# A change to a kernel

A Trainium2 kernel in Tile for eight cores. Each change is traced through the code before it is run; then its result is given, and at the end why.

## The inputs

From the reference program:

~~~python
D_MODEL = 2048
BATCH = 1
SEQ = 512
DEPTH = 1
BRANCH_W = D_MODEL // 2
HEAD_DIM = 128
N_HEADS_A = BRANCH_W // HEAD_DIM
DH_A = HEAD_DIM // 2
DV_A = HEAD_DIM
N_HEADS_B = BRANCH_W // HEAD_DIM
N_KV_B = N_HEADS_B // 4
GROUP_B = N_HEADS_B // N_KV_B
DH_B = HEAD_DIM
ROPE_THETA = 10000.0
GRID_W = 64
Q_BLOCK = 128
EPS = 1e-6
COL_SIZES = (
    N_HEADS_A * 2 * DH_A,
    N_HEADS_A * 2 * DH_A,
    N_HEADS_A * DV_A,
    BRANCH_W,
    N_HEADS_B * DH_B,
    N_KV_B * DH_B,
    N_KV_B * DH_B,
    BRANCH_W,
    D_MODEL,
    D_MODEL,
)
COL_TOTAL = int(sum(COL_SIZES))
SPLIT_POINTS = tuple(int(c) for c in np.cumsum(COL_SIZES)[:-1])
kernel_name = "hybrid_gated_diffattn_axialgqa_block"
_drawn_inputs = setup_float32
def setup_float32(seed: int = 0) -> dict:
    key = jax.random.key(0)
    ks = jax.random.split(key, 16)
    f32 = jnp.float32
    x = jax.random.normal(ks[0], (BATCH, SEQ, D_MODEL), f32)
    norm_g = 1.0 + 0.01 * jax.random.normal(ks[1], (DEPTH, D_MODEL), f32)
    w_in = jax.random.normal(ks[2], (DEPTH, D_MODEL, COL_TOTAL), f32) * D_MODEL ** -0.5
    lambda_q1 = 0.1 * jax.random.normal(ks[3], (DEPTH, DH_A), f32)
    lambda_k1 = 0.1 * jax.random.normal(ks[4], (DEPTH, DH_A), f32)
    lambda_q2 = 0.1 * jax.random.normal(ks[5], (DEPTH, DH_A), f32)
    lambda_k2 = 0.1 * jax.random.normal(ks[6], (DEPTH, DH_A), f32)
    subln_g = 1.0 + 0.01 * jax.random.normal(ks[7], (DEPTH, DV_A), f32)
    q_norm_g = 1.0 + 0.01 * jax.random.normal(ks[8], (DEPTH, DH_B), f32)
    k_norm_g = 1.0 + 0.01 * jax.random.normal(ks[9], (DEPTH, DH_B), f32)
    w_out_a = jax.random.normal(ks[10], (DEPTH, BRANCH_W, D_MODEL), f32) * BRANCH_W ** -0.5
    w_out_b = jax.random.normal(ks[11], (DEPTH, BRANCH_W, D_MODEL), f32) * BRANCH_W ** -0.5
    w_o = jax.random.normal(ks[12], (DEPTH, D_MODEL, D_MODEL), f32) * D_MODEL ** -0.5
    final_g = 1.0 + 0.01 * jax.random.normal(ks[13], (D_MODEL,), f32)
    return {"x": x, "norm_g": norm_g, "w_in": w_in,
            "lambda_q1": lambda_q1, "lambda_k1": lambda_k1,
            "lambda_q2": lambda_q2, "lambda_k2": lambda_k2,
            "subln_g": subln_g, "q_norm_g": q_norm_g, "k_norm_g": k_norm_g,
            "w_out_a": w_out_a, "w_out_b": w_out_b, "w_o": w_o, "final_g": final_g}
def setup_float32(seed=0):
    import zlib
    import numpy as np
    out = dict(_drawn_inputs(seed))
    spreads = {}
    factors = {'norm_g': 8.0,
     'lambda_q1': 8.0,
     'lambda_k1': 5.961,
     'lambda_q2': 8.0,
     'lambda_k2': 2.728,
     'subln_g': 8.0,
     'q_norm_g': 8.0,
     'k_norm_g': 8.0,
     'final_g': 5.551}
    for name, (base, spread) in spreads.items():
        noise = np.random.default_rng([zlib.crc32(name.encode()), seed]).standard_normal(out[name].shape)
        drawn = base * np.exp(spread * noise) if base else spread * noise
        out[name] = __import__('jax').numpy.asarray(drawn.astype(out[name].dtype))
    for name, factor in factors.items():
        out[name] = (out[name] * factor).astype(out[name].dtype)
    return out
def setup_inputs():
    return {k: jnp.asarray(v).astype(jnp.bfloat16) for k, v in setup_float32(0).items()}
~~~

## The kernel

This version passes the check below. Lines that stand in the diff are not repeated here, as marked.

~~~python
import numpy as np
from concourse import mybir
import concourse.bass as bass
from concourse.masks import make_identity
BF = mybir.dt.bfloat16
F16 = mybir.dt.float16
F32 = mybir.dt.float32
I32 = mybir.dt.int32
AF = mybir.ActivationFunctionType
OP = mybir.AluOpType
AX = mybir.AxisListType
EPS = 1e-6
GROUPS = [list(range(8))]
def input_shard_spec():
    return {}
def _tables():
    inv = 1.0 / (10000.0 ** (np.arange(0, 64, 2, dtype=np.float32) / np.float32(64)))
    s = np.arange(512, dtype=np.float32)
    angs = [s[:, None] * inv, np.floor(s / 64)[:, None] * inv, (s % 64)[:, None] * inv]
    cos = np.concatenate([np.concatenate([np.cos(a), np.cos(a)], 1) for a in angs], 1)
    sin = np.concatenate([np.concatenate([-np.sin(a), np.sin(a)], 1) for a in angs], 1)
    both = np.stack([cos, sin], 1).reshape(4, 128, 2, 192).transpose(1, 2, 0, 3)
    return np.ascontiguousarray(both.reshape(128, 2 * 4 * 192)).astype(np.float16)
def kernel(tc, ins, outs):
    nc = tc.nc
    x, w = ins["x"], ins["w_in"]
    tab = nc.inline_tensor(_tables(), name="ropetab")
    out = outs[0]
    pid_sp = nc.sync.partition_id()
    o128 = nc.sync.snap(pid_sp * 128)
    o64 = nc.sync.snap(pid_sp * 64)
    o256 = nc.sync.snap(pid_sp * 256)
    g2 = nc.vector.snap((nc.vector.partition_id() // 4) * 2)
# ... lines 34 to 39 stand in the diff
            if bufs:
                kw = dict(bufs=bufs, tag=tag or name)
            return sb.tile(shape, dt, name=name, **kw)
        def acc(name, tag="f"):
# ... lines 44 to 61 stand in the diff
            y = t([128, n], F32, tagp + "_y")
            q = t([128, n], F32, tagp + "_q")
            nc.vector.tensor_scalar(v[:], src, scale, EPS, op0=OP.mult, op1=OP.add)
            nc.vector.tensor_scalar(h[:], v[:], -0.5, None, op0=OP.mult)
            nc.vector.tensor_scalar(
                y[:].bitcast(I32), v[:].bitcast(I32), 1, None, op0=OP.logical_shift_right
            )
            nc.vector.tensor_scalar(
                y[:].bitcast(I32), y[:].bitcast(I32), -1.0, float(0x5F3759DF),
                op0=OP.mult, op1=OP.add,
            )
            for it in range(2):
                nc.vector.tensor_tensor(q[:], y[:], y[:], op=OP.mult)
                nc.vector.tensor_tensor(q[:], q[:], h[:], op=OP.mult)
                nc.vector.scalar_tensor_tensor(
                    dst if it == 1 else y[:], q[:], 1.5, y[:], op0=OP.add, op1=OP.mult
                )
        xt = t([128, 4, 2048], BF, "xt", bufs=1, tag="xm")
        gn16 = t([16, 128], BF, "gn16")
        w1 = t([128, 16, 4, 128], BF, "w1", bufs=1, tag="w1")
        wkv = t([128, 16, 64], BF, "wkv")
        wz = t([128, 16, 2, 128], BF, "wz", bufs=1, tag="wz")
        wg = t([128, 16, 2, 256], BF, "wg")
        woa = t([128, 8, 256], BF, "woa")
        wob = t([128, 8, 256], BF, "wob")
        wo = t([128, 16, 256], BF, "wo")
        rt = t([128, 2, 4, 192], F16, "rt", bufs=1, tag="rt")
        lam4 = t([128, 4, 64], BF, "lam4")
        gq = t([128, 128], BF, "gq")
        gk = t([128, 128], BF, "gk")
        gs = t([128, 128], BF, "gs")
        gf = t([128, 256], BF, "gf")
        xr = x[0].rearrange("(s p) d -> p s d", p=128)
        wr = w[0].rearrange("(k p) c -> p k c", p=128)
        def load_x(c):
            nc.sync.dma_start(
                out=xt[:, :, c * 256:(c + 1) * 256], in_=xr[:, :, c * 256:(c + 1) * 256]
            )
        def load_gate(j, base, kk, n):
            ks = slice(n * kk, n * kk + n)
            nc.sync.dma_start(out=wg[:, ks, j, :], in_=wr[:, ks, bass.ds(o256 + base, 256)])
        load_x(0)
        nc.scalar.dma_start(out=gn16[:], in_=ins["norm_g"][0].rearrange("(k p) -> k p", p=128))
        load_x(1)
        for c in range(8):
            ks = slice(2 * c, 2 * c + 2)
            if c > 1:
                load_x(c)
            if c % 2 == 0:
                load_gate(0, 6656, c // 2, 4)
            for j, base in enumerate((0, 1024, 4096, 2048)):
                nc.sync.dma_start(
                    out=w1[:, ks, j, :], in_=wr[:, ks, bass.ds(o128 + base, 128)]
                )
            if c % 2 == 0:
                ks = slice(2 * c, 2 * c + 4)
                nc.sync.dma_start(out=wkv[:, ks, :], in_=wr[:, ks, bass.ds(o64 + 5120, 64)])
            if c == 4:
                nc.sync.dma_start(out=rt[:], in_=tab[:, :].rearrange("p (a s c) -> p a s c", a=2, s=4))
                for tl, n in ((gq, "q_norm_g"), (gk, "k_norm_g"), (gs, "subln_g")):
                    nc.sync.dma_start(out=tl[:], in_=ins[n][0].partition_broadcast(128))
        for j, n in enumerate(("lambda_q1", "lambda_k1", "lambda_q2", "lambda_k2")):
            nc.sync.dma_start(out=lam4[:, j, :], in_=ins[n][0].partition_broadcast(128))
        for kk in range(4):
            for j, base in enumerate((3072, 5632)):
                ks = slice(4 * kk, 4 * kk + 4)
                nc.sync.dma_start(
                    out=wz[:, ks, j, :], in_=wr[:, ks, bass.ds(o128 + base, 128)]
                )
        for kk in range(4):
            load_gate(1, 8704, kk, 4)
        for tl, n in ((woa, "w_out_a"), (wob, "w_out_b")):
            nc.sync.dma_start(
                out=tl[:],
                in_=ins[n][0].rearrange("(k p) c -> p k c", p=128)[:, :, bass.ds(o256, 256)],
            )
        for kk in range(2):
            ks = slice(8 * kk, 8 * kk + 8)
            nc.sync.dma_start(
                out=wo[:, ks, :],
                in_=ins["w_o"][0].rearrange("(k p) c -> p k c", p=128)[:, ks, bass.ds(o256, 256)],
            )
        xres = t([128, 4, 256], BF, "xres", bufs=1, tag="rt")
        nc.sync.dma_start(out=xres[:], in_=xr[:, :, bass.ds(o256, 256)])
        nc.sync.dma_start(
            out=gf[:], in_=ins["final_g"][bass.ds(o256, 256)].partition_broadcast(128)
        )
        idb = t([128, 128], BF, "idb")
        idh = t([128, 128], F16, "idh")
        onesh = t([128, 128], F16, "onesh")
        epst = t([128, 1], F32, "epst")
# ... lines 153 to 178 stand in the diff
                    gpa[c][:], wg[:, k, 0, c * 128:(c + 1) * 128], xT[:, k, :],
                    start=(k == 0), stop=(k == 15),
                )
        def proj_kv(k, s):
            nc.tensor.matmul(
                kvp[:, s * 64:(s + 1) * 64], xT[:, k, s * 128:(s + 1) * 128], wkv[:, k, :],
                start=(k == 0 and s == 0), stop=(k == 15), skip_group_check=True,
            )
        def proj(k, s):
            nc.tensor.matmul(
                qkv[s][:], xT[:, k, s * 128:(s + 1) * 128], w1[:, k].rearrange("p a b -> p (a b)"),
                start=(k == 0), stop=(k == 15),
# ... lines 191 to 221 stand in the diff
        rsqrt(rstd[:], sst[:], 4, 1.0 / 2048, "rx")
        hrstd = t([128, 4], F32, "hrstd")
        nc.vector.tensor_scalar(hrstd[:], rstd[:], 0.5, None, op0=OP.mult)
# ... lines 225 to 235 stand in the diff
        nc.vector.reduce_sum(lsum[:], lprod[:], axis=AX.X)
        lexp = t([128, 2], F32, "lexp")
        nc.scalar.activation(lexp[:], lsum[:], AF.Exp)
        nlam = t([128, 1], F32, "nlam")
        nc.vector.scalar_tensor_tensor(
            nlam[:], lexp[:, 1:2], -0.2, lexp[:, 0:1], op0=OP.add, op1=OP.subtract
        )
        tabf = t([128, 2, 4, 384], F16, "tabf")
        tabk = t([128, 2, 4, 128], F16, "tabk")
        def swapped(ap):
            return ap.rearrange("p (b h f) -> p b h f", h=2, f=32)[:, :, ::-1, :]
        def blocks(ap):
            return ap.rearrange("p (b h f) -> p b h f", h=2, f=32)
        gsw = t([128, 2, 128], BF, "gsw")
        for j, g in enumerate((gq, gk)):
            nc.gpsimd.tensor_copy(blocks(gsw[:, j, :]), swapped(g[:]))
        for a in range(2):
            nc.gpsimd.tensor_copy(
                tabf[:, a, :, 0:256].rearrange("p s (b c) -> p s b c", b=4),
                rt[:, a, :, 0:64].unsqueeze(2).to_broadcast([128, 4, 4, 64]),
            )
            for j, dst, g in ((0, tabf[:, a, :, 256:384], gq), (1, tabk[:, a], gk)):
                gg = g[:] if a == 0 else gsw[:, j, :]
                nc.gpsimd.tensor_tensor(
# ... lines 260 to 270 stand in the diff
        mallt = t([128, 2, 8, 512], BF, "mallt", bufs=1, tag="xm")
        mall = [mallt[:, h] for h in range(2)]
        fallt = t([128, 4, 8, 258], BF, "fallt")
        def send(cc, j, dst, src):
            inc = cc.remote_dma_broadcast_einops(
# ... lines 276 to 317 stand in the diff
                    nc.tensor.matmul(
# ... lines 319 to 339 stand in the diff
                    nc.tensor.matmul(
# ... lines 341 to 434 stand in the diff
                jo = t([128, 128], BF, "jo", bufs=2)
                nc.scalar.activation(jo[:], oA[:, q * 128:(q + 1) * 128], AF.Square, accum_out=so[:, q:q + 1])
            ro = t([128, 4], F32, "ro")
            ri = t([128, 4], F32, "ri")
            sn = t([128, 4], F32, "sn")
            nc.vector.reciprocal(ri[:], denA[:, :, 0])
            nc.vector.tensor_tensor(sn[:], ri[:], ri[:], op=OP.mult)
            nc.vector.tensor_tensor(sn[:], sn[:], so[:], op=OP.mult)
            rsqrt(ro[:], sn[:], 4, 1.0 / 128, "ro")
            nc.vector.tensor_tensor(ro[:], ro[:], ri[:], op=OP.mult)
# ... lines 445 to 478 stand in the diff
                for b, (wt, oall) in enumerate(((woa, oallA), (wob, oallB))):
                    y = acc(f"y{h}{b}", "fs"[b])
                    for c in range(2):
                        for k in range(8):
                            nc.tensor.matmul(
                                y[:, c * 256:(c + 1) * 256], wt[:, k, c * 128:(c + 1) * 128],
                                oall[:, k, hs], start=(k == 0), stop=(k == 7),
                            )
                    m = t([128, 2, 256], BF, f"m{b}", bufs=2)
                    nc.vector.scalar_tensor_tensor(
                        m[:], thg[:, b, :, hs], 1.0, y[:].rearrange("p (c s) -> p c s", c=2),
                        op0=OP.add, op1=OP.mult,
                    )
                    ys.append(m)
                mT = t([128, 512], BF, "mT", bufs=2)
                nc.vector.tensor_tensor(
                    mT[:], ys[0][:].rearrange("p c s -> p (c s)"), ys[1][:].rearrange("p c s -> p (c s)"), op=OP.add
                )
                send(cc, 3 + h, mall[h], mT[:])
            ots = t([128, 2, 8, 256], BF, "ots", bufs=1, tag="wz")
            for s in range(4):
                h, sl = s // 2, s % 2
                yo = acc(f"yo{s}")
                for k in range(16):
                    lo = (k % 2) * 256 + sl * 128
                    nc.tensor.matmul(
                        yo[:, 0:256], mall[h][:, k // 2, lo:lo + 128],
                        wo[:, k, :], start=(k == 0), stop=(k == 15),
                    )
                fin = t([128, 258], BF, "fin", bufs=2)
                xn = t([128, 256], F32, "xn", bufs=2)
                nc.vector.scalar_tensor_tensor(
                    xn[:], yo[:, 0:256], 0.5, xres[:, s, :], op0=OP.mult, op1=OP.add
                )
                jf = t([128, 256], BF, "jf", bufs=2)
                fsq = t([128, 1], F32, "fsq", bufs=2)
                nc.scalar.activation(jf[:], xn[:], AF.Square, accum_out=fsq[:])
                nc.vector.tensor_tensor(fin[:, 0:256], xn[:], gf[:], op=OP.mult)
                nc.vector.tensor_copy(fin[:, 256:257], fsq[:])
                nc.vector.tensor_tensor(fin[:, 257:258], fsq[:], fin[:, 256:257], op=OP.subtract)
                fall = fallt[:, s]
                send(cc, 5 + s, fall, fin[:])
                fs = t([128, 1], F32, f"fs{s}")
                nc.vector.reduce_sum(fs[:], fall[:, :, 256:258], axis=AX.XY)
                fr = t([128, 1], F32, f"fr{s}")
                nc.scalar.activation(fr[:], fs[:], AF.Sqrt, bias=epst[:], scale=1.0 / 2048)
                nc.vector.reciprocal(fr[:], fr[:])
                ot = ots[:, s % 2]
                nc.vector.tensor_scalar(ot, fall[:, :, 0:256], fr[:], None, op0=OP.mult)
                nc.sync.dma_start(
                    out=out[0, s * 128:(s + 1) * 128, :], in_=ot.rearrange("p r c -> p (r c)")
                )
~~~

## The check

Each version is built for the chip and then run in the instruction-level simulator with its race detector on. The run must end, and the outputs must be finite and agree with the reference within bounds. A version can fail by a data race, a semaphore race, a deadlock, NaN or inf, wrong values, a read of memory that it has not written, or a refusal by the build. The simulator fills memory that was never written with NaN and refuses most reads of bytes that still belong to an earlier tile. Tile gives a tile its slot at its first write; tiles of one tag take their slots in the order in which the code first writes them, while other ready work may be reordered; a deadlock over slots is found when the kernel is built.

## Change 1, to the kernel above

~~~diff
--- before.py
+++ after.py
@@ -34,6 +34,7 @@
     with (
         tc.sbuf_pool(name="sb", bufs=1) as sb,
         tc.psum_pool(name="ps", bufs=1) as ps,
+        tc.manual_schedule(engines={mybir.EngineType.PE}),
     ):
         def t(shape, dt, name, bufs=None, tag=None):
             kw = {}
@@ -44,18 +45,10 @@
             return ps.tile([128, 512], F32, name=name, tag=tag, bufs=2)
         def po(name, shape=(128, 512)):
             return ps.tile(list(shape), F32, name=name, tag="o", bufs=2)
-        halves = []
         turn = [0]
-        def tp_bank(tag):
-            b = ps.tile([128, 2, 4, 128], BF, name="tpb_" + tag, tag=tag, bufs=1)
-            halves.extend([b[:, 0], b[:, 1]])
-        def tp(dt, name):
-            h = halves[turn[0] % len(halves)]
+        def bank(name):
             turn[0] += 1
-            return h if dt == BF else h.bitcast(dt)
-        tp_bank("tp")
-        def kv_bank(name):
-            return ps.tile([128, 512], F32, name=name, tag="kv", bufs=1)
+            return ps.tile([128, 512], F32, name=name, tag=("tp", "kv")[turn[0] % 2], bufs=1)
         def rsqrt(dst, src, n, scale, tagp):
             v = t([128, n], F32, tagp + "_v")
             h = t([128, n], F32, tagp + "_h")
@@ -153,26 +146,33 @@
         nc.vector.memset(epst[:], EPS)
         warm = t([128, 512], BF, "warm", bufs=1, tag="junk")
         nc.vector.memset(warm[:], 0.0)
-        wp = kv_bank("wp")
-        for i in range(9):
+        wp = bank("wp")
+        for i in range(8):
             nc.tensor.matmul(wp[:], warm[:, 0:128], warm[:], start=True, stop=True)
         make_identity(nc, idb[:])
         nc.vector.tensor_copy(idh[:], idb[:])
         nc.vector.memset(onesh[:], 1.0)
-        gT_ps = tp(BF, "gT_ps")
-        nc.tensor.transpose(gT_ps[:, 0, 0:16], gn16[:], idb[0:16, 0:16])
+        xpb = bank("xpb")[:].bitcast(BF).rearrange("p (h s c) -> p h s c", h=2, s=4)
+        nc.tensor.transpose(xpb[:, 1, 3, 0:16], gn16[:], idb[0:16, 0:16])
         gT = t([128, 16], F32, "gT")
-        nc.vector.tensor_copy(gT[:], gT_ps[:, 0, 0:16])
+        nc.vector.tensor_copy(gT[:], xpb[:, 1, 3, 0:16])
         xT = t([128, 16, 512], F16, "xT")
         qkv = [acc(f"qkv{s}", "sf"[s % 2]) for s in range(4)]
-        kvp = kv_bank("kvp")
+        kvp = bank("kvp")
         gpa = [po(f"gpa{c}") for c in range(2)]
+        junk = t([128, 512], BF, "junk", bufs=1, tag="junk")
+        ss = t([128, 4, 4], F32, "ss")
         def xpose(k):
-            p = tp(BF, f"xp{k}")
-            for s in range(4):
-                nc.tensor.transpose(p[:, s, :], xt[:, s, k * 128:(k + 1) * 128], idb[:])
-            src = p.rearrange("p a b -> p (a b)")
+            for s in range(4):
+                nc.tensor.transpose(xpb[:, k % 2, s, :], xt[:, s, k * 128:(k + 1) * 128], idb[:])
+            src = xpb[:, k % 2].rearrange("p a b -> p (a b)")
             nc.vector.tensor_scalar(xT[:, k, :], src, gT[:, k:k + 1], None, op0=OP.mult)
+            if k % 4 == 3:
+                for s in range(4):
+                    nc.scalar.activation(
+                        junk[:], xt[:, s, (k - 3) * 128:(k + 1) * 128], AF.Square,
+                        accum_out=ss[:, s, k // 4:k // 4 + 1],
+                    )
         def proj_gate(k):
             for c in range(2):
                 nc.tensor.matmul(
@@ -191,31 +191,18 @@
             )
         TAIL = 12
         xpose(0)
+        xpose(1)
+        done = 2
         for k in range(TAIL):
-            xpose(k + 1)
             proj_gate(k)
             for s in range(4):
                 proj(k, s)
             for s in range(4):
                 proj_kv(k, s)
-        for k in range(TAIL, 16):
-            if k < 15:
-                xpose(k + 1)
-            for s in range(4):
-                proj_kv(k, s)
-        for s in range(4):
-            for k in range(TAIL, 16):
-                proj(k, s)
-        for k in range(TAIL, 16):
-            proj_gate(k)
-        junk = t([128, 512], BF, "junk", bufs=1, tag="junk")
-        ss = t([128, 4, 4], F32, "ss")
-        for h in range(4):
-            for s in range(4):
-                nc.scalar.activation(
-                    junk[:], xt[:, s, h * 512:(h + 1) * 512], AF.Square,
-                    accum_out=ss[:, s, h:h + 1],
-                )
+            for _ in range(2 if k >= 8 else 1):
+                if done < 16:
+                    xpose(done)
+                    done += 1
         sst = t([128, 4], F32, "sst")
         nc.vector.reduce_sum(sst[:], ss[:], axis=AX.X)
         rstd = t([128, 4], F32, "rstd")
@@ -225,11 +212,6 @@
         dgr = t([128, 4, 128], F16, "dgr")
         for s in range(4):
             nc.vector.tensor_scalar(dgr[:, s, :], idh[:], rstd[:, s:s + 1], None, op0=OP.mult)
-        rbp = kv_bank("rbp")
-        for s in range(4):
-            nc.tensor.matmul(rbp[:, s * 128:(s + 1) * 128], onesh[:], dgr[:, s, :], start=True, stop=True)
-        rbc = t([128, 512], F32, "rbc")
-        nc.scalar.copy(rbc[:], rbp[:])
         lprod = t([128, 2, 64], F32, "lprod")
         nc.vector.tensor_tensor(lprod[:], lam4[:, 0::2, :], lam4[:, 1::2, :], op=OP.mult)
         lsum = t([128, 2], F32, "lsum")
@@ -260,11 +242,6 @@
                     dst, rt[:, a, :, 64:192], gg.unsqueeze(1).to_broadcast([128, 4, 128]), op=OP.mult
                 )
         kvm = t([128, 256], F16, "kvm")
-        nc.vector.tensor_tensor(
-            kvm[:].rearrange("p (s c) -> p s c", s=4),
-            kvp[:, 0:256].rearrange("p (s c) -> p s c", s=4),
-            rstd[:].unsqueeze(2).to_broadcast([128, 4, 64]), op=OP.mult,
-        )
         kvall = t([128, 8, 256], F16, "kvall")
         oallA = t([128, 8, 512], BF, "oallA")
         oallB = t([128, 8, 512], BF, "oallB")
@@ -276,42 +253,52 @@
                 dst, src, remote_sem=cc.sems[j], repeat="R p f -> S p R f"
             )
             cc.wait_inc(cc.sems[j], inc, acquire=[dst])
-        tp_bank("kv")
         X = t([128, 4, 512], F16, "X")
         R = t([128, 4, 384], F16, "R")
         qTA = t([128, 512], F16, "qTA")
         kTA = t([128, 512], F16, "kTA")
         qTB = t([128, 512], F16, "qTB")
-        ssq = t([128, 4], F32, "ssq")
+        kTB = t([128, 512], F16, "kTB")
+        ssqk = t([128, 8], F32, "ssqk")
+        rqk = t([128, 8], F32, "rqk")
         scq = t([128, 4], F32, "scq")
         ZA = t([128, 4, 128], BF, "ZA")
         ZB = t([128, 4, 128], BF, "ZB")
         thg = t([128, 2, 2, 512], BF, "thg")
-        def rope():
-            for s in range(4):
-                nc.scalar.activation(X[:, s, :], qkv[s][:], AF.Copy, scale=rstd[:, s:s + 1])
-                t1 = t([128, 384], F16, "t1", bufs=2)
-                t2 = t([128, 384], F16, "t2", bufs=2)
-                nc.vector.tensor_tensor(t1[:], X[:, s, 0:384], tabf[:, 0, s, :], op=OP.mult)
-                nc.vector.tensor_tensor(
-                    blocks(t2[:]), swapped(X[:, s, 0:384]), blocks(tabf[:, 1, s, :]), op=OP.mult
-                )
-                nc.vector.tensor_tensor(R[:, s, :], t1[:], t2[:], op=OP.add)
-            for j, dst in ((1, kTA), (0, qTA), (2, qTB)):
-                p = tp(F16, f"rT{j}")
-                for s in range(4):
-                    nc.tensor.transpose(p[:, s, :], R[:, s, j * 128:(j + 1) * 128], idh[:])
-                nc.scalar.activation(
-                    dst[:], p.rearrange("p a b -> p (a b)"), AF.Copy,
-                    scale=0.125 if j == 0 else 1.0,
-                )
-        def qnorm():
-            for s in range(4):
-                jq = t([128, 128], F16, "jq", bufs=2)
-                nc.scalar.activation(jq[:], X[:, s, 256:384], AF.Square, accum_out=ssq[:, s:s + 1])
-            rsqrt(scq[:], ssq[:], 4, 1.0 / 128, "rq")
-            nc.vector.tensor_scalar(scq[:], scq[:], 128.0 ** -0.5, None, op0=OP.mult)
-        def zgates():
+        rbc = t([128, 512], F16, "rbc")
+        ga16 = t([128, 2, 512], F16, "ga16")
+        def rope(s):
+            nc.scalar.activation(X[:, s, :], qkv[s][:], AF.Copy, scale=rstd[:, s:s + 1])
+            t1 = t([128, 384], F16, "t1", bufs=2)
+            t2 = t([128, 384], F16, "t2", bufs=2)
+            nc.vector.tensor_tensor(t1[:], X[:, s, 0:384], tabf[:, 0, s, :], op=OP.mult)
+            nc.vector.tensor_tensor(
+                blocks(t2[:]), swapped(X[:, s, 0:384]), blocks(tabf[:, 1, s, :]), op=OP.mult
+            )
+            nc.vector.tensor_tensor(R[:, s, :], t1[:], t2[:], op=OP.add)
+        def halves(b, dt=F16):
+            return b[:].bitcast(dt).rearrange("p (h s c) -> p h s c", h=2, s=4)
+        def rope_T(s):
+            for j in range(3):
+                nc.tensor.transpose(rT[j][:, s, :], R[:, s, j * 128:(j + 1) * 128], idh[:])
+        def flat(ap):
+            return ap.rearrange("p a b -> p (a b)")
+        def z_post(s, zp):
+            th_z = t([128, 256], F32, "th_z", bufs=2)
+            nc.scalar.activation(th_z[:], zp[:, 0:256], AF.Tanh, scale=hrstd[:, s:s + 1])
+            zs = t([128, 256], F32, "zs", bufs=2)
+            nc.vector.scalar_tensor_tensor(
+                zs[:], th_z[:], 1.0, zp[:, 0:256], op0=OP.add, op1=OP.mult
+            )
+            nc.gpsimd.tensor_scalar(ZB[:, s, :], zs[:, 128:256], hrstd[:, s:s + 1], None, op0=OP.mult)
+            za = t([128, 128], F32, "za", bufs=2)
+            nc.gpsimd.tensor_scalar(za[:], zs[:, 0:128], hrstd[:, s:s + 1], 0.8, op0=OP.mult, op1=OP.mult)
+            nc.gpsimd.tensor_tensor(ZA[:, s, :], za[:], gs[:], op=OP.mult)
+        def gate_act(b, c, src):
+            gt = t([128, 512], F32, "gt", bufs=2)
+            nc.vector.tensor_tensor(gt[:], src, rbc[:], op=OP.mult)
+            nc.scalar.activation(thg[:, b, c, :], gt[:], AF.Tanh, scale=0.5)
+        def filler():
             for s in range(4):
                 zp = acc(f"zp{s}")
                 for k in range(16):
@@ -319,21 +306,9 @@
                         zp[:, 0:256], xT[:, k, s * 128:(s + 1) * 128],
                         wz[:, k].rearrange("p a b -> p (a b)"), start=(k == 0), stop=(k == 15),
                     )
-                th_z = t([128, 256], F32, "th_z", bufs=2)
-                nc.scalar.activation(th_z[:], zp[:, 0:256], AF.Tanh, scale=hrstd[:, s:s + 1])
-                zs = t([128, 256], F32, "zs", bufs=2)
-                nc.vector.scalar_tensor_tensor(
-                    zs[:], th_z[:], 1.0, zp[:, 0:256], op0=OP.add, op1=OP.mult
-                )
-                nc.gpsimd.tensor_scalar(ZB[:, s, :], zs[:, 128:256], hrstd[:, s:s + 1], None, op0=OP.mult)
-                za = t([128, 128], F32, "za", bufs=2)
-                nc.gpsimd.tensor_scalar(za[:], zs[:, 0:128], hrstd[:, s:s + 1], 0.8, op0=OP.mult, op1=OP.mult)
-                nc.gpsimd.tensor_tensor(ZA[:, s, :], za[:], gs[:], op=OP.mult)
-        def gate_act(b, c, gp):
-            gt = t([128, 512], F32, "gt", bufs=2)
-            nc.vector.tensor_tensor(gt[:], gp[:], rbc[:], op=OP.mult)
-            nc.scalar.activation(thg[:, b, c, :], gt[:], AF.Tanh, scale=0.5)
-        def mgates_b():
+                    if k == 15:
+                        z_post(s, zp)
+                    yield 1
             for c in range(2):
                 gp = acc(f"gp{c}")
                 for k in range(16):
@@ -341,94 +316,106 @@
                         gp[:], wg[:, k, 1, c * 128:(c + 1) * 128], xT[:, k, :],
                         start=(k == 0), stop=(k == 15),
                     )
-                gate_act(1, c, gp)
-        def attn_pv(PT, P, o, q, V, evac):
-            pt = tp(BF, "pt")
+                    if k == 15:
+                        gate_act(1, c, gp[:])
+                    yield 2
+        fillit = filler()
+        filled = [0]
+        def fill(n):
+            while n > 0:
+                step = next(fillit, None)
+                if step is None:
+                    return
+                n -= step
+                filled[0] += step
+        denA = t([128, 4, 2], F32, "denA")
+        denB = t([128, 4], F32, "denB")
+        kr = t([128, 4, 128], F16, "kr")
+        vB = t([128, 4, 128], F16, "vB")
+        kn = t([128, 4, 128], F16, "kn")
+        def a_scores(q):
+            st = {}
+            for h in range(2):
+                P = t([128, 512], BF, f"P{h}", bufs=2)
+                sp = acc(f"sA{q}{h}", "s")
+                nc.tensor.matmul(
+                    sp[:], qTA[64 * h:64 * h + 64, q * 128:(q + 1) * 128],
+                    kTA[64 * h:64 * h + 64, :], start=True, stop=True,
+                )
+                nb = t([128, 1], F32, "nb", bufs=4)
+                nc.vector.reduce_max(nb[:], sp[:], axis=AX.X, negate=True)
+                nc.scalar.activation(P[:], sp[:], AF.Exp, bias=nb[:], accum_out=denA[:, q, h:h + 1])
+                st[h] = P
+            rc = t([128, 1], F32, "rc", bufs=2)
+            cf = t([128, 1], F32, "cf", bufs=2)
+            nc.vector.reciprocal(rc[:], denA[:, q, 1:2])
+            nc.vector.scalar_tensor_tensor(
+                cf[:], rc[:], nlam[:], denA[:, q, 0:1], op0=OP.mult, op1=OP.mult
+            )
+            dg = t([128, 128], BF, "dg", bufs=2)
+            nc.vector.tensor_scalar(dg[:], idb[:], cf[:], None, op0=OP.mult)
+            return st[0], st[1], dg
+        def a_T(q, st):
+            P1, P2, dg = st
+            pt = bank(f"ptA{q}")
             for kb in range(4):
-                nc.tensor.transpose(pt[:, kb, :], P[:, kb * 128:(kb + 1) * 128], idb[:])
-            evac(PT[:], pt.rearrange("p a b -> p (a b)"))
+                ks = slice(kb * 128, (kb + 1) * 128)
+                nc.tensor.matmul(pt[:, ks], P1[:, ks], idb[:], start=True, stop=False)
+                nc.tensor.matmul(pt[:, ks], P2[:, ks], dg[:], start=False, stop=True)
+            PT = t([128, 512], BF, "PT", bufs=2)
+            nc.scalar.copy(PT[:], pt[:])
+            return PT
+        def pv(o, q, PT, V):
             for kb in range(4):
                 nc.tensor.matmul(
-                    o[:, q * 128:(q + 1) * 128], PT[:, kb, :], V(kb),
+                    o[:, q * 128:(q + 1) * 128], PT[:, kb * 128:(kb + 1) * 128], V(kb),
                     start=(kb == 0), stop=(kb == 3),
                 )
-        denA = t([128, 4, 2], F32, "denA")
-        def attn_a():
-            oA = po("oA")
-            for q in range(4):
-                P1 = t([128, 512], BF, "P1", bufs=2)
-                P2 = t([128, 512], BF, "P2", bufs=2)
-                for h, P in ((0, P1), (1, P2)):
-                    sp = acc(f"sA{q}{h}", "s")
-                    nc.tensor.matmul(
-                        sp[:], qTA[64 * h:64 * h + 64, q * 128:(q + 1) * 128],
-                        kTA[64 * h:64 * h + 64, :], start=True, stop=True,
-                    )
-                    nb = t([128, 1], F32, "nb", bufs=4)
-                    nc.vector.reduce_max(nb[:], sp[:], axis=AX.X, negate=True)
-                    nc.scalar.activation(P[:], sp[:], AF.Exp, bias=nb[:], accum_out=denA[:, q, h:h + 1])
-                rc = t([128, 1], F32, "rc", bufs=2)
-                cf = t([128, 1], F32, "cf", bufs=2)
-                nc.vector.reciprocal(rc[:], denA[:, q, 1:2])
-                nc.vector.scalar_tensor_tensor(
-                    cf[:], rc[:], nlam[:], denA[:, q, 0:1], op0=OP.mult, op1=OP.mult
-                )
-                Pd = t([128, 512], BF, "Pd", bufs=2)
-                nc.vector.scalar_tensor_tensor(
-                    Pd[:], P2[:], cf[:], P1[:], op0=OP.mult, op1=OP.add
-                )
-                PT = t([128, 4, 128], BF, "PT", bufs=2)
-                attn_pv(PT, Pd, oA, q, lambda kb: X[:, kb, 384:512], nc.scalar.copy)
-            return oA
-        def attn_b_kv():
-            kr = t([128, 4, 128], F16, "kr")
-            vB = t([128, 4, 128], F16, "vB")
+        def b_kv():
             for dst, base in ((kr, 0), (vB, 4)):
                 nc.vector.tensor_copy(
                     dst[:].rearrange("p s (i c) -> p i s c", i=2),
                     kvall[:, bass.ds(g2 + base, 2), :].rearrange("p i (s c) -> p i s c", s=4),
                 )
-            ssk = t([128, 4], F32, "ssk")
             for s in range(4):
                 jk = t([128, 128], F16, "jk", bufs=2)
-                nc.scalar.activation(jk[:], kr[:, s, :], AF.Square, accum_out=ssk[:, s:s + 1])
-            rk = t([128, 4], F32, "rk")
-            rsqrt(rk[:], ssk[:], 4, 1.0 / 128, "rk")
+                nc.scalar.activation(jk[:], kr[:, s, :], AF.Square, accum_out=ssqk[:, 4 + s:5 + s])
             k1 = t([128, 512], F16, "k1")
             k2 = t([128, 512], F16, "k2")
-            krf = kr[:].rearrange("p s c -> p (s c)")
-            nc.vector.tensor_tensor(k1[:], krf, tabk[:, 0].rearrange("p s c -> p (s c)"), op=OP.mult)
-            nc.vector.tensor_tensor(
-                blocks(k2[:]), swapped(krf), blocks(tabk[:, 1].rearrange("p s c -> p (s c)")), op=OP.mult
-            )
-            nc.vector.tensor_tensor(k1[:], k1[:], k2[:], op=OP.add)
-            pk = tp(F16, "pk")
-            kn = t([128, 4, 128], F16, "kn")
-            for s in range(4):
-                nc.vector.tensor_scalar(kn[:, s, :], k1[:, s * 128:(s + 1) * 128], rk[:, s:s + 1], None, op0=OP.mult)
+            krf = flat(kr[:])
+            nc.gpsimd.tensor_tensor(k1[:], krf, flat(tabk[:, 0]), op=OP.mult)
+            nc.gpsimd.tensor_tensor(blocks(k2[:]), swapped(krf), blocks(flat(tabk[:, 1])), op=OP.mult)
+            nc.gpsimd.tensor_tensor(k1[:], k1[:], k2[:], op=OP.add)
+            rsqrt(rqk[:], ssqk[:], 8, 1.0 / 128, "rqk")
+            nc.vector.tensor_scalar(scq[:], rqk[:, 0:4], 128.0 ** -0.5, None, op0=OP.mult)
+            for s in range(4):
+                nc.vector.tensor_scalar(
+                    kn[:, s, :], k1[:, s * 128:(s + 1) * 128], rqk[:, 4 + s:5 + s], None, op0=OP.mult
+                )
+        def b_kT():
+            pk = halves(bank("pk"))[:, 0]
+            for s in range(4):
                 nc.tensor.transpose(pk[:, s, :], kn[:, s, :], idh[:])
-            kTB = t([128, 512], F16, "kTB")
-            nc.scalar.copy(kTB[:], pk.rearrange("p a b -> p (a b)"))
-            return kTB, vB
-        def attn_b(kTB, vB):
-            oB = po("oB")
-            denB = t([128, 4], F32, "denB")
-            for q in range(4):
-                sp = acc(f"sB{q}", "s")
-                nc.tensor.matmul(sp[:], qTB[:, q * 128:(q + 1) * 128], kTB[:], start=True, stop=True)
-                PB = t([128, 512], BF, "PB", bufs=2)
-                mx = t([128, 1], F32, "mx", bufs=2)
-                nb = t([128, 1], F32, "nbB", bufs=2)
-                nc.vector.reduce_max(mx[:], sp[:], axis=AX.X, negate=True)
-                nc.vector.tensor_scalar(nb[:], mx[:], scq[:, q:q + 1], None, op0=OP.mult)
-                nc.scalar.activation(
-                    PB[:], sp[:], AF.Exp, bias=nb[:], scale=scq[:, q:q + 1], accum_out=denB[:, q:q + 1]
-                )
-                PT = t([128, 4, 128], BF, "PT", bufs=2)
-                attn_pv(PT, PB, oB, q, lambda kb: vB[:, kb, :], nc.vector.tensor_copy)
-            rdB = t([128, 4], F32, "rdB")
-            nc.vector.reciprocal(rdB[:], denB[:])
-            return oB, rdB
+            nc.scalar.copy(kTB[:], flat(pk))
+        def b_scores(q):
+            sp = acc(f"sB{q}", "s")
+            nc.tensor.matmul(sp[:], qTB[:, q * 128:(q + 1) * 128], kTB[:], start=True, stop=True)
+            PB = t([128, 512], BF, "P0", bufs=2)
+            mx = t([128, 1], F32, "mx", bufs=2)
+            nb = t([128, 1], F32, "nbB", bufs=2)
+            nc.vector.reduce_max(mx[:], sp[:], axis=AX.X, negate=True)
+            nc.vector.tensor_scalar(nb[:], mx[:], scq[:, q:q + 1], None, op0=OP.mult)
+            nc.scalar.activation(
+                PB[:], sp[:], AF.Exp, bias=nb[:], scale=scq[:, q:q + 1], accum_out=denB[:, q:q + 1]
+            )
+            return PB
+        def b_T(q, PB):
+            pt = halves(bank(f"ptB{q}"), BF)[:, 0]
+            for kb in range(4):
+                nc.tensor.transpose(pt[:, kb, :], PB[:, kb * 128:(kb + 1) * 128], idb[:])
+            PT = t([128, 512], BF, "PT", bufs=2)
+            nc.vector.tensor_copy(PT[:], flat(pt))
+            return PT
         def subln(oA):
             so = t([128, 4], F32, "so")
             for q in range(4):
@@ -445,34 +432,102 @@
             return ro
         def gate_o(o, sc, Z, nm):
             og = t([128, 4, 128], BF, "og" + nm)
-            p = tp(BF, "oT" + nm)
             for q in range(4):
                 nc.vector.scalar_tensor_tensor(
                     og[:, q, :], o[:, q * 128:(q + 1) * 128], sc[:, q:q + 1], Z[:, q, :],
                     op0=OP.mult, op1=OP.mult,
                 )
+            return og
+        def gate_T(og, nm):
+            p = halves(bank("oT" + nm), BF)[:, 0]
+            for q in range(4):
                 nc.tensor.transpose(p[:, q, :], og[:, q, :], idb[:])
             oT = t([128, 512], BF, "oTs" + nm)
-            nc.vector.tensor_copy(oT[:], p.rearrange("p a b -> p (a b)"))
+            nc.vector.tensor_copy(oT[:], flat(p))
             return oT
         with tc.collective(
-            replica_groups=GROUPS, shared_outs=[kvall[:], oallA[:], oallB[:], mallt[:], fallt[:]], sems=9
+            replica_groups=GROUPS,
+            shared_outs=[kvall[:], oallA[:], oallB[:], mallt[:], fallt[:]], sems=9,
         ) as cc:
+            for k in range(TAIL, 16):
+                for s in range(4):
+                    proj_kv(k, s)
+            nc.vector.tensor_tensor(
+                kvm[:].rearrange("p (s c) -> p s c", s=4),
+                kvp[:, 0:256].rearrange("p (s c) -> p s c", s=4),
+                rstd[:].unsqueeze(2).to_broadcast([128, 4, 64]), op=OP.mult,
+            )
             send(cc, 0, kvall[:], kvm[:])
-            rope()
+            for s in range(4):
+                for k in range(TAIL, 16):
+                    proj(k, s)
+                rope(s)
+                if s == 1:
+                    rb_a, rb_b = halves(bank("rTa")), halves(bank("rTb"))
+                    rT = [rb_a[:, 0], rb_a[:, 1], rb_b[:, 0]]
+                if s >= 2:
+                    rope_T(s - 2)
+            proj_gate(12)
+            rope_T(2)
+            proj_gate(13)
+            proj_gate(14)
+            rope_T(3)
+            nc.scalar.copy(kTA[:], flat(rT[1]))
+            nc.vector.tensor_scalar(qTA[:], flat(rT[0]), 0.125, None, op0=OP.mult)
+            proj_gate(15)
+            fill(4)
             for c in range(2):
-                gate_act(0, c, gpa[c])
-            oA = attn_a()
+                nc.scalar.copy(ga16[:, c, :], gpa[c][:])
+            sA = a_scores(0)
+            nc.scalar.copy(qTB[:], flat(rT[2]))
+            rbp = bank("rbp")
+            for s in range(4):
+                nc.tensor.matmul(rbp[:, s * 128:(s + 1) * 128], onesh[:], dgr[:, s, :], start=True, stop=True)
+            nc.scalar.copy(rbc[:], rbp[:])
+            oA = po("oA")
+            oB = po("oB")
+            vA = lambda kb: X[:, kb, 384:512]
+            vBf = lambda kb: vB[:, kb, :]
+            fill(8)
+            for q in range(4):
+                cur = sA
+                if q < 3:
+                    sA = a_scores(q + 1)
+                    fill(1)
+                else:
+                    b_kT()
+                    sB = b_scores(0)
+                PT = a_T(q, cur)
+                if q == 0:
+                    for s in range(4):
+                        jq = t([128, 128], F16, "jq", bufs=2)
+                        nc.scalar.activation(jq[:], X[:, s, 256:384], AF.Square, accum_out=ssqk[:, s:s + 1])
+                if q == 1:
+                    b_kv()
+                fill(5)
+                pv(oA, q, PT, vA)
             ro = subln(oA)
-            kTB, vB = attn_b_kv()
-            qnorm()
-            oB, rdB = attn_b(kTB, vB)
-            zgates()
-            oTA = gate_o(oA, ro, ZA, "A")
+            for q in range(4):
+                cur = sB
+                if q < 3:
+                    sB = b_scores(q + 1)
+                PT = b_T(q, cur)
+                fill(6)
+                pv(oB, q, PT, vBf)
+            fill(64 - filled[0])
+            ogA = gate_o(oA, ro, ZA, "A")
+            fill(4)
+            oTA = gate_T(ogA, "A")
             send(cc, 1, oallA[:], oTA[:])
-            oTB = gate_o(oB, rdB, ZB, "B")
+            rdB = t([128, 4], F32, "rdB")
+            nc.vector.reciprocal(rdB[:], denB[:])
+            ogB = gate_o(oB, rdB, ZB, "B")
+            fill(10)
+            oTB = gate_T(ogB, "B")
             send(cc, 2, oallB[:], oTB[:])
-            mgates_b()
+            for c in range(2):
+                gate_act(0, c, ga16[:, c, :])
+            fill(1000)
             for h in range(2):
                 hs = slice(h * 256, (h + 1) * 256)
                 ys = []
~~~

### Trace

1. Inventory, in diff order.
   - `tc.manual_schedule(engines={PE})` fixes the PE order to the code order.
   - `tp_bank`/`tp`/`kv_bank` become `bank`, which alternates the one-slot PSUM tags "tp" and "kv".
   - Warm-up and `gn16` transpose use `bank` tiles; `junk` and `ss` move up and the squares move into `xpose`.
   - The projection loop changes its transpose lead; the tails, `kvm` and `rbp` move into the collective.
   - `rope` splits into `rope`/`rope_T`; z and second-gate matmuls become the generator `filler`.
   - Attention A transposes by two accumulating matmuls; `rbc` becomes F16; new tiles `ga16`, `dg`, `ssqk`, `rqk`.
   - k rotation moves to GpSimd; `gate_o` splits off `gate_T`.

2. PSUM capacity: "s" 2, "f" 2, "o" 2, "tp" 1, "kv" 1 give 8 banks. A [128,512] F32 tile is 2048 B, one bank. Viewed as BF it is 1024 elements, matching h=2, s=4, c=128. This bitcast halves the element size, unlike the printed `y[:].bitcast(I32)`; the view's element count fits, and nothing printed shows a limit.

3. `turn` counts: wp 1 kv, xpb 2 tp, kvp 3 kv, rTa 4 tp, rTb 5 kv, rbp 6 tp, ptA0 7 kv, ptA1 8 tp, ptA2 9 kv, pk 10 tp, ptA3 11 kv, ptB0 12 tp, ptB1 kv, ptB2 tp, ptB3 kv, oTA 16 tp, oTB 17 kv.
   Does any tile need a slot whose last reader waits for later PE work? rTa needs the last `xT` scaling of xpb, whose transposes precede. rTb needs `kvm`, whose `proj_kv` tail precedes. rbp needs the `kTA`/`qTA` copies, which follow only `rope_T(3)`. ptA0 needs the `qTB` copy. pk needs PT of q=1; ptA3 needs PT of q=2; ptB0 needs the `kTB` copy. Every releasing read depends only on earlier PE instructions, so the fixed order has no cycle here.

4. Transpose lead. `done` starts at 2. k=0 ends with xpose(2), k=7 with xpose(9), k=8 with 10 and 11, k=9 with 12 and 13, k=10 with 14 and 15. `proj(k)` uses `xT[:, k]`, written before it at every k; the tails use 12..15. Squares run at k=3,7,11,15 over columns `(k-3)*128:(k+1)*128`, filling `ss[:, s, 0..3]`; all 16 cells exist before `reduce_sum`. `junk` shares its tag with `warm`, whose readers are the eight warm-up matmuls at the head of the PE order.

5. Does PE writing one half of xpb collide with DVE reading the other half? The Trainium skill's PSUM page makes a same bank and quadrant access by two engines an error. Both halves are one tile, and Tile orders same-bank accesses of two engines inside one tensor. The same closes `nc.scalar.copy(kTA[:], flat(rT[1]))` against the DVE read of `rT[0]`, both in rTa.

6. Accumulation flags. `a_T`: `start=True, stop=False` on P1, then `start=False, stop=True` on P2, per kb. The kb=1 start clears the bank's bits, yet kb=0 is already finished and only bits are cleared, as that page says. Result: P1 transposed plus P2 transposed with column q scaled by `cf[q]`, equal to the old `Pd` transposed. kvp keeps one start at k=0, s=0, so the other three column groups overwrite on clear bits; nothing else writes that bank until rTb. zp groups held open across `fill` have banks of their own.

7. Filler count. fill(4)=4, fill(8)=12; q=0: 18, q=1: 24, q=2: 30, q=3: 35; four times 6 in B: 59; `fill(64 - filled[0])` gives 5, reaching 64. zp3's k=15 runs `z_post` before its yield, so ZA and ZB exist before `gate_o`. The gp steps count 2, begin at the next fill(4), and `fill(1000)` drains them; `thg[:, 1]` is complete before the y matmuls. `thg[:, 0]` comes from ga16, copied after `proj_gate(15)`.

8. Slots of "f": qkv1, qkv3, zp0..3, gp0, gp1, y, yo. zp0 starts in fill(4) after `rope(1)`; each reuse needs ACT or DVE reads of finished groups. "s": qkv0, qkv2, sA.., sB.., y. "o": gpa0 and gpa1 are read by the ga16 copies before oA and oB are first written by `pv`. All close.

9. SBUF rings. P0 has two slots: P0(q+1) is written while P0(q) lives, and `a_T(q)` precedes `a_scores(q+2)`. At q=3 PB(0) takes P0(2)'s slot, freed by `a_T(2)`; PB(1) needs `a_T(3)`, earlier in PE order; PB(2) needs `b_T(0)`, also earlier. `dg` and `PT` with two slots behave alike. Could PE stall for ever at `b_kT`? It waits for `kn`, hence `kvall`, hence send 0, whose `kvm` needs only matmuls at the head of the collective on every core. No cycle.

10. First writes. `ssqk` columns 0:4 come at q=0 and 4:8 in `b_kv` at q=1; the rsqrt over 8 follows both. `scq` is written before `b_scores(0)`. `rT` is assigned at s=1, before `rope_T(0)` at s=2; R rows 0..3 are transposed after their ropes, and rT copies follow `rope_T(3)`. `rbc` is written before any `gate_act`. `rdB` follows all four denB columns.

11. Engine legality. The GpSimd operations read kr, tabk, k1, k2, all SBUF; the reversed view already serves a GpSimd copy in `gsw`. They stay within a partition. Transposes write the input dtype: BF with idb, F16 with idh. In `a_T` P, idb and dg are BF; output is F32. The two K=64 score matmuls at partitions 0 and 64 write separate tiles.

12. Values. `ga16` holds raw sums of about 8 in spread, well inside F16; rstd near 1 in F16 loses about 5e-4. `cf` rounded to BF in `dg` errs by at most 2^-8 relative, the scale of rounding P itself. A bounded loss, not a gross one.

13. Space: ga16 adds 2048 B, dg 512 B; rbc saves 1024, Pd 2048, PB 2048. Net lower. mallt takes xt's slot after all transposes and squares.

14. Weighing: no fault follows from the printed lines. The riskiest new access is the PE order at `b_kT`, closed by `send(cc, 0, kvall[:], kvm[:])` before any of it; the size-changing PSUM bitcast is the leftover build risk. Forecast: it should pass.

Verdict before the run: it passes the check (chance of passing: 80 in 100).

### Result

The version passed the check.

## Why change 1 passed

A near version read memory that it had not written, or went out of bounds:

~~~text
concourse.bass_interp.WorkerFailure: Worker process crashed during simulation: 1 (exit code 1), 2 (exit code 1), 3 (exit code 1), 4 (exit code 1), 5 (exit code 1), 6 (exit code 1), 7 (exit code 1), 8 (exit code 1)
Worker 1 raised RuntimeError: Attempt to read data for sbuf tensor ZA_507 (id: 61) accessed memory that's uninitialized
(The other workers' errors are in this exception's `raised`, and on stderr.)
~~~

From that version to this one:

~~~diff
--- before.py
+++ after.py
@@ -321,4 +321,5 @@
                     yield 2
         fillit = filler()
+        filled = [0]
         def fill(n):
             while n > 0:
@@ -327,4 +328,5 @@
                     return
                 n -= step
+                filled[0] += step
         denA = t([128, 4, 2], F32, "denA")
         denB = t([128, 4], F32, "denB")
@@ -511,8 +513,9 @@
                     sB = b_scores(q + 1)
                 PT = b_T(q, cur)
-                fill(4)
+                fill(6)
                 pv(oB, q, PT, vBf)
-                if q == 1:
-                    ogA = gate_o(oA, ro, ZA, "A")
+            fill(64 - filled[0])
+            ogA = gate_o(oA, ro, ZA, "A")
+            fill(4)
             oTA = gate_T(ogA, "A")
             send(cc, 1, oallA[:], oTA[:])
~~~

The easiest place to break was the consumer of the generator. `gate_o` reads `Z[:, q, :]` for q 0 to 3, so all four `z_post` calls must be issued before it; zp3's comes in filler step 64 (`if k == 15`). Tile orders a read after a write that the code has already issued, and cannot order it after a later one; that rule follows from tracing dependencies in code order.

Here 12 steps precede the A loop, which brings them to 35. Four `fill(6)` make 59, and `fill(64 - filled[0])` adds 5 for exactly 64. The line therefore stays right if the earlier counts are retuned without passing 64.

In the near version the B loop used `fill(4)` and called `gate_o(oA, ro, ZA, "A")` at q == 1. With the other counts as printed, that is 35 + 4 + 4 = 43 steps. zp0 and zp1 end at 16 and 32, and zp2 has 11 of its 16, so `ZA[:, 2, :]` and `ZA[:, 3, :]` had no writer yet. The message names `ZA_507` as uninitialized; rows 2 and 3 are the likely bytes. All eight workers crashed.

The trace in hindsight. Step 7 decided it: its counts 12, 18, 24, 30, 35, 59 and 64 recount correctly, and it sees that zp3's `z_post` runs before its yield. Two steps overstate. Step 3, "depends only on earlier PE instructions": the `kTB` copy that frees ptB0's slot also needs `kn`, hence `kvall`, filled by sends from all eight cores. Step 9, "needs only matmuls at the head of the collective": `kvp` also holds k = 0 to 11 from before it, and `kvm` reads `rstd`. Both conclusions stand, since those matmuls come earlier. The pass settles, for build and simulator, step 2's doubt about the size-changing PSUM bitcast and step 12's rounding; the chip is not run.

To carry over. When work is handed out in counted pieces from a generator, sum the pieces issued before each consumer and check that the last write it needs is among them; Tile orders a read only behind writes already issued.
